# A change to a kernel

A Trainium2 kernel in raw Bass. Each change is traced through the code before it is run; then its result is given, and at the end why.

## The inputs

From the reference program:

~~~python
D_MODEL = 1024
BATCH = 1
SEQ = 128
DEPTH = 2
DEC_BATCH = 1
DEC_SEQ = 512
PAST_LEN = 128
GRID_W = 64
HEAD_DIM = 64
H_A = 4
H_B = 8
H_C = 8
KV_C = 2
NA_KH = 8
NA_KW = 16
ROPE_THETA = 10000.0
N_EXPERTS = 16
N_GROUPS = 4
EXPERTS_PER_GROUP = N_EXPERTS // N_GROUPS
TOP_K = 2
D_EXPERT = 256
Q_BLOCK = 128
N_BRANCH = 3
BRANCH_W = H_B * HEAD_DIM
LN_EPS = 1e-5
RMS_EPS = 1e-6
IN_SPLITS = (2 * H_A * HEAD_DIM, 2 * H_A * HEAD_DIM, H_A * 2 * HEAD_DIM,
             H_B * HEAD_DIM, H_B * HEAD_DIM, H_B * HEAD_DIM,
             H_C * HEAD_DIM, KV_C * HEAD_DIM, KV_C * HEAD_DIM)
V_PIECES = (2, 5, 8)
kernel_name = 'hybrid_diffusion_parallel_mixer_step'
~~~

The reference program's inputs, by name, type and shape:

~~~text
x_prompt: float32 [1, 128, 1024]
x_sample: float32 [1, 512, 1024]
c: float32 [1, 1024]
cache_a_k: float32 [1, 2, 128, 2, 4, 64]
cache_a_v: float32 [1, 2, 128, 4, 128]
cache_b_k: float32 [1, 2, 128, 8, 64]
cache_b_v: float32 [1, 2, 128, 8, 64]
cache_c_k: float32 [1, 2, 128, 2, 64]
cache_c_v: float32 [1, 2, 128, 2, 64]
c_ctx: float32 [1024]
w_mod: float32 [2, 1024, 6144]
b_mod: float32 [2, 6144]
w_in: float32 [2, 1024, 3840]
w_gate: float32 [2, 1024, 3072]
b_gate: float32 [2, 3072]
lam: float32 [2, 4, 64]
a_subln: float32 [2, 128]
rpb: float32 [2, 8, 15, 31]
c_qnorm: float32 [2, 64]
c_knorm: float32 [2, 64]
w_br: float32 [2, 3, 512, 1024]
w_o: float32 [2, 1024, 1024]
ln_g: float32 [2, 2, 1024]
ln_b: float32 [2, 2, 1024]
w_router: float32 [1024, 16]
router_bias: float32 [16]
moe_w1: float32 [2, 16, 1024, 256]
moe_w3: float32 [2, 16, 1024, 256]
moe_w2: float32 [2, 16, 256, 1024]
~~~

## The kernel

This version passes the check below. Parts that the changes do not touch are left out, as marked.

~~~python
import math
import numpy as np
import concourse.bass as bass
from concourse import mybir
from contextlib import ExitStack
D = 1024
KB = D // 128
DEPTH = 2
LAT = 4
NT = LAT + 1
CTX = LAT
TOK = NT * 128
LTOK = LAT * 128
HD = 64
NE = 16
# ... lines 16 to 53 left out
NB = NE + 1
# ... lines 55 to 113 left out
def build_kernel(nc, A, OUT):
    f32, bf16, u32, i32 = mybir.dt.float32, mybir.dt.bfloat16, mybir.dt.uint32, mybir.dt.int32
    ALU, ACT, AX = mybir.AluOpType, mybir.ActivationFunctionType, mybir.AxisListType
    ctx = ExitStack()
    def sb(name, shape):
        return ctx.enter_context(nc.sbuf_tensor(name, shape, f32))
    sems = []
    def sem(name):
        s = ctx.enter_context(nc.semaphore(name))
        sems.append(s)
        return s
    with ctx:
# ... lines 126 to 151 left out
        idx = ctx.enter_context(nc.sbuf_tensor("idx", [128, NE + 1], u32))
        yrow = ctx.enter_context(nc.sbuf_tensor("yrow", [128, 2, NT], u32))
        ovi = ctx.enter_context(nc.sbuf_tensor("ovi", [128, EXTRA + 1], i32))
        small_i = sb("small_i", [128, 2])
# ... lines 156 to 163 left out
        def area(start, size):
            return R[:, start:start + size]
# ... lines 166 to 181 left out
        squares = area(9728, 1024).rearrange("p (s n) -> p s n", s=2)
        gain_cos = area(11264, 512).rearrange("p (w t d) -> p w t d", w=2, t=LAT)
# ... lines 184 to 190 stand in the diff
        yg = area(10240, 512)
        h2 = area(13824, 2048).rearrange("p (s n) -> p s n", s=2)
        SH = area(15872, 2048).rearrange("p (v n) -> p v n", v=2)
        SC = area(24064, 2048).rearrange("p (v n) -> p v n", v=2)
        route = area(11264, 20 * NT * NE).rearrange("p (a t e) -> p a t e", a=20, t=NT)
# ... lines 196 to 198 left out
        G2 = area(15872, 2048).rearrange("p (v n) -> p v n", v=2)
        zf = zT[:].rearrange("p k t -> p (k t)")
        xg = zf[:, 0:3072].rearrange("p (s n) -> p s n", s=3)
        xgT = zf[:, 3072:5120].rearrange("p (s k t) -> p s k t", s=2, k=KB)
        ysb = area(0, 2048).rearrange("p (s n) -> p s n", s=2)
# ... lines 204 to 209 stand in the diff
        rowsF = area(0, 2048).rearrange("p (a n) -> p a n", a=2)
        def flat(bank, n):
            return ps[:, bank:bank + 2, :].rearrange("p b n -> p (b n)")[:, 0:n]
# ... lines 213 to 238 left out
        pe_rt, pe_h, pe_e = sem("router_ready"), sem("hidden_ready"), sem("expert_ready")
        v_chain = sem("dve_chain")
# ... lines 241 to 243 left out
        mrow_out = sem("mod_rows_stored")
        g1_in, g_in, g2_in = sem("first_gate_loaded"), sem("modulation_rows_loaded"), sem("second_gate_loaded")
# ... lines 246 to 253 stand in the diff
        v_rinv, v_prow, v_oev, v_anorm = sem("rinv_ready"), sem("probs_normed"), sem("o_kept"), sem("diff_out_normed")
# ... lines 255 to 260 stand in the diff
        v_gain, g_x = sem("gain_applied"), sem("offset_added")
        v_lam, v_x = sem("lambda_dots"), sem("x_final")
# ... lines 263 to 269 left out
            def step(self, ins, s, wait=True):
                ins.then_inc(s, 1)
                self.n[s.num] = self.n.get(s.num, 0) + 1
                if wait:
                    self.eng.wait_ge(s, self.n[s.num])
# ... lines 275 to 281 left out
        QU = [i for i, (br, c, t) in enumerate(PU) if CHUNK_TYPE[c] != "v"]
        def by_dve(c, t):
            return c in (6, 7) or (c in (0, 1) and t < LAT)
        DU = [i for i, (br, c, t) in enumerate(PU) if by_dve(c, t)]
        AU = [i for i, (br, c, t) in enumerate(PU) if not by_dve(c, t) or c in (6, 7)]
# ... lines 287 to 306 left out
        def chunk_banks(c):
            br, kind, i, n = c
# ... lines 309 to 362 left out
        def mod_columns(ch, src):
            cols = modcol[:].rearrange("p (j b) v -> p j b v", b=4)
            biased = bmod[:, 0:16].rearrange("p (j b) -> p j b", b=4).unsqueeze(3).to_broadcast([128, STRIPS, 4, 2])
            ch.step(nc.vector.tensor_tensor(cols, src.rearrange("p (b j v) -> p j b v", b=4, v=2), biased, ALU.add), v_chain)
            shift, scale = modcol[:, 0:KB, :], modcol[:, KB:2 * KB, :]
            ch.step(nc.vector.tensor_scalar(scale, scale, 1.0, None, ALU.add), v_chain)
            term = small[:, 40:56].rearrange("p (k v) -> p k v", v=2)
            gain, offset = (lncol[:, a, :].unsqueeze(2).to_broadcast([128, KB, 2]) for a in range(2))
            ch.step(nc.vector.tensor_tensor(term, scale, offset, ALU.mult), v_chain)
            ch.step(nc.vector.tensor_tensor(shift, shift, term, ALU.add), v_chain)
            ch.step(nc.vector.tensor_tensor(scale, scale, gain, ALU.mult), v_mod)
        y_all = A["y_rows"].rearrange("b p n -> (b p) n")
        def fetch_outputs(pool, t):
            for k, Y in enumerate((Y1, Y2)):
                pool.indirect_dma_start(out=Y[:, t, :], out_offset=None, in_=y_all,
                                        in_offset=bass.IndirectOffsetOnAxis(ap=yrow[:, k, t:t + 1], axis=0)).then_inc(yt_in[t], 16)
        def fetch_and_scale(pool, ch):
            for t in range(4):
                fetch_outputs(pool, t)
            scale_power(pool, ch, 0)
# ... lines 383 to 400 stand in the diff
            pieces, n_pieces = STREAM[layer], len(STREAM[layer])
            last_layer = layer + 1 == DEPTH
            tail_slots = [slot_of(layer, i) for i in range(n_pieces - 3, n_pieces)]
            with nc.Block() as block:
                @block.sync
                def _(sp):
                    if layer == 0:
                        sp.dma_start(cs[:], A["cs"]).then_inc(cs_in, 16)
                        sp.dma_start(sel[:], A["sel"]).then_inc(sel_in, 16)
# ... lines 410 to 414 left out
                    def load(i, lay, at):
                        s = slot_of(layer, i)
                        sp.dma_start(ring[:, s, :], A["wall"][lay, at]).then_inc(full[s], 16)
                    if layer:
                        for t in range(NT):
                            sp.wait_ge(yt_in[t], 32)
# ... lines 421 to 438 left out
                def _(pool):
                    ch = Chain(pool)
                    if layer == 0:
                        ch.step(nc.gpsimd.memset(half[:], -0.5), g_half)
                        pool.wait_ge(pe_mod, 1)
                        pool.dma_start(zf[:, 0:256 + 2 * NT], A["counting"]).then_inc(count_in, 16)
                        for n, t in names:
                            pool.dma_start(t[:], A[n]).then_inc(consts_in, 16)
# ... lines 447 to 451 left out
                    def load_bias(b):
                        pool.dma_start(WB[:], A["bias"][layer, 2 * b:2 * b + 2].rearrange("s p r u -> p s r u")).then_inc(bias_in, 16)
# ... lines 454 to 463 left out
                    for br in range(3):
# ... lines 465 to 467 left out
                        elif layer:
                            for t in range(NT):
                                pool.wait_ge(a_n, t + 1)
                            pool.dma_start(A["x_state"].rearrange("t p n -> p t n"), x[:]).then_inc(x_out, 16)
                        pool.dma_start(KT[:, 0:ns, 640:768], A["cache_kT"][layer, br][:, 0:ns, :]).then_inc(cache_k_in, 16)
                        pool.dma_start(V[:, 5, 0:vw], A["cache_v"][layer, br][:, 0:vw]).then_inc(cache_v_in, 16)
# ... lines 474 to 482 left out
                        for c in CHUNKS[br]:
# ... lines 484 to 502 left out
                            if typ in ("v", "kv"):
                                pool.wait_ge(a_copy, AU.index(i) + 1)
                                pool.dma_start(OUT[("av", "bv", "cv")[br]][layer], V[:, CTX, 0:vw]).then_inc(new_v_out, 16)
# ... lines 506 to 517 left out
                    pool.dma_start(rows[:], A["rows"][layer]).then_inc(rows_in, 16)
                    pool.wait_ge(mrow_out, 16 * 2 * STRIPS)
                    def spread(dst, q, s):
                        for v in range(2):
                            pool.dma_start(dst[:, v, :], A["mrows"][v, q].partition_broadcast(128)).then_inc(s, 16)
                    spread(G1, 0, g1_in)
                    spread(SH, 1, g_in)
                    spread(SC, 2, g_in)
                    if not last_layer:
                        pool.wait_ge(v_z, 3 * KB)
                        pool.dma_start(par[:], A["par"][layer + 1]).then_inc(next_par_in, 16)
                    for t in range(NT):
                        pool.wait_ge(v_lnv, (NT if layer else 0) + t + 1)
                        ch.step(nc.gpsimd.tensor_tensor(lnst[:, t, 15:16], small[:, 32 + t:33 + t], half[:, 0:1], ALU.pow), g_rs)
                    def gather(e, s):
                        pool.indirect_dma_start(out=xg[:, s, :], out_offset=None, in_=A["h_rows"],
# ... lines 534 to 546 stand in the diff
                    pool.wait_ge(rows_in, 16)
                    if layer == 0:
# ... lines 549 to 556 left out
                    pool.wait_ge(g2_in, 32)
                    for s in range(3):
                        pool.wait_ge(xg_in[s], 16 * len(range(s, NB, 3)))
                    pool.dma_reset(all_sems)
                @block.tensor
                def _(pe):
                    piece, owed, waited = [0], [0], set()
                    by_pe = [i for i in range(n_pieces) if not summed_by_dve(layer, i)]
                    def take(kind, j=0):
                        i = by_pe[piece[0] + j]
                        assert pieces[i][1][0] == kind, (pieces[i], kind)
# ... lines 568 to 849 left out
                    def transpose_h2(t):
                        pe.wait_ge(v_h2, t + 1)
# ... lines 852 to 904 left out
                    last.then_inc(pe_rank, 1)
                    def fill_slots(e):
# ... lines 907 to 911 left out
                        last.then_inc(pe_idx, 1)
                    def transpose_tokens(e):
                        pe.wait_ge(xg_in[e % 3], 16 * (e // 3 + 1))
                        if e:
                            pe.wait_ge(a_xg, e)
# ... lines 917 to 919 left out
                        last.then_inc(pe_xg, 1)
# ... lines 921 to 925 left out
                                          xgT[:, e % 2, k, :], k == 0, k == KB - 1, frees=k < KB - 1)
                        return last
# ... lines 928 to 934 stand in the diff
                                last = mm(ps[:, 4 + n, :], he[:, e % 2, m, :], w[:, m, 512 * n:512 * n + 512], m == 0, m == 1, frees=False)
                        last.then_inc(pe_e, 1)
# ... lines 937 to 939 left out
                    for e in range(NB):
                        pe.wait_ge(a_xg, e + 1)
# ... lines 942 to 944 left out
                        if e + 1 < NB:
# ... lines 946 to 954 left out
                        if e + 3 < NB:
                            fill_slots(e + 3)
                    expert_out(NB - 1, take("w2"))
# ... lines 958 to 960 left out
                def _(act):
# ... lines 962 to 975 left out
                    def store_mod(g):
                        for j in range(STRIPS):
                            q, half_row = divmod(STRIPS * (g - 1) + j, 2)
                            act.dma_start(A["mrows"][:, q, 512 * half_row:512 * half_row + 512], modraw[32 * j:32 * j + 2, :]).then_inc(mrow_out, 16)
                        n_stored[0] += 1
                    def modulate(t):
                        v = int(t == CTX)
                        for k in range(KB // 2 if layer else KB):
# ... lines 984 to 988 left out
                            ch.step(nc.scalar.activation(hT[:, k, 128 * t:128 * t + 128], src, ACT.Identity, scale=modcol[:, KB + k, v:v + 1],
                                                         bias=modcol[:, k, v:v + 1]), a_hT)
                    def norm_tile(t):
                        act.wait_ge(v_nmr, t + 1)
                        ch.step(nc.scalar.activation(x[:, t, :], x[:, t, :], ACT.Identity, scale=lnst[:, t, 15:16], bias=lnst[:, t, 14:15]), a_n)
                    if layer == 0:
                        act.dma_start(ident[:], A["ident"]).then_inc(ident_in, 16)
                        for t in range(NT):
                            act.dma_start(x[:, t, :], A["x"][t]).then_inc(xt_in[t], 16)
                        act.dma_start(par[:], A["par"][0]).then_inc(par_in, 16)
                        act.wait_ge(cs_in, 16)
                        ch.step(nc.scalar.activation(cexp, cs[:], ACT.Exp, scale=-1.0), a_cs)
                        for t in range(NT):
                            act.wait_ge(pe_xT, 2 * t + 2)
                            ch.step(nc.scalar.copy(hT[:, :, 128 * t:128 * t + 128], flat(4 * (t % 2), 1024).rearrange("p (k n) -> p k n", k=KB)), a_raw)
                        keep_mod(6)
                        act.wait_ge(v_mod, 1)
                        modulate(CTX)
# ... lines 1007 to 1014 stand in the diff
                        if q >= 2:
                            act.wait_ge(pe_tp, q - 1)
# ... lines 1017 to 1019 left out
                    def keep_unit(q):
# ... lines 1021 to 1024 left out
                        if CHUNK_TYPE[c] == "q":
                            ch.step(nc.scalar.activation(QT[:, :, 128 * t:128 * t + 128], src, ACT.Copy, scale=HD ** -0.5), a_qk)
                        else:
                            ch.step(nc.scalar.copy(KT[:, 0:nb, 128 * t:128 * t + 128], src), a_qk)
                    def project(br):
                        for c in CHUNKS[br]:
# ... lines 1031 to 1038 stand in the diff
                                    act.wait_ge(pe_acc, i + 1)
                                    if br == 2:
                                        q = QU.index(i)
# ... lines 1042 to 1044 left out
                                        ch.step(nc.scalar.activation(squares[:, q % 2, 0:n], ps[:, bank_of(i), 0:n], ACT.Square), a_raw_c)
                                        ins = nc.scalar.copy(raw[:, q % 2, 0:n], ps[:, bank_of(i), 0:n])
# ... lines 1047 to 1052 left out
                                    elif CHUNK_TYPE[c] in ("v", "kv"):
                                        if t == CTX and br:
# ... lines 1055 to 1060 left out
                                    if c != 6:
                                        ch.step(nc.scalar.copy(dst, src), a_copy)
# ... lines 1063 to 1077 left out
                    def gates(br, hs):
                        for h in hs:
# ... lines 1080 to 1087 left out
                            ch.step(nc.scalar.activation(sg[br][:, m, 320 * part:320 * part + 320], ps[:, 6 + part, 0:320], ACT.Tanh,
                                                         scale=0.5, bias=bgate[:, 8 * br + m:8 * br + m + 1]), a_sg)
# ... lines 1090 to 1132 left out
                    for br in range(3):
                        project(br)
                        attend(br)
                        if layer == 0 and br == 0:
                            for lo in range(NE + 1, NE + EXTRA, 4):
                                n = min(4, NE + EXTRA - lo)
                                act.dma_start(A["y_rows"][lo:lo + n], A["x"][0:n]).then_inc(y_init, 16)
                    def keep_h2(t):
                        act.wait_ge(v_h2, t + 1)
                        act.dma_start(A["h_rows"][128 * t:128 * t + 128, :], h2[:, t % 2, :]).then_inc(h_out[t % 2], 16)
                        act.wait_ge(pe_hT, t + 1)
                        ch.step(nc.scalar.copy(hT[:, :, 128 * t:128 * t + 128], flat(6, 1024).rearrange("p (k t) -> p k t", k=KB)), a_h2T)
                    act.wait_ge(v_z, 3 * KB)
                    for t in range(NT):
                        act.dma_start(x[:, t, :], (A["x_state"] if layer else A["x"])[t]).then_inc(xt_in[t], 16)
# ... lines 1148 to 1150 left out
                    ch.step(nc.scalar.activation(route[:, 0].rearrange("p t e -> p (t e)"), ps[:, 5, 0:NT * NE], ACT.Exp, scale=-1.0), a_rt)
                    if not last_layer:
                        keep_mod(1)
                    def keep_tokens(e):
                        act.wait_ge(pe_xg, e + 1)
# ... lines 1156 to 1178 stand in the diff
                def _(dve):
                    ch = Chain(dve)
                    V_ = nc.vector
                    def lambdas():
# ... lines 1183 to 1185 left out
                        ch.step(V_.reduce_sum(small[:, 0:2], lp, axis=AX.X), v_lam)
# ... lines 1187 to 1191 left out
                    def negated_mean(t):
                        dve.wait_ge(g_rs, t + 1)
                        ch.step(V_.tensor_scalar(lnst[:, t, 14:15], lnst[:, t, 12:13], lnst[:, t, 15:16], -1.0, ALU.mult, ALU.mult), v_nmr)
                    def modulate_half(t):
                        v = int(t == CTX)
# ... lines 1197 to 1219 left out
                        dve.wait_ge(consts_in, 16 * len(names))
                    else:
# ... lines 1222 to 1228 stand in the diff
                                add_outputs(ch, t)
                            if t:
                                modulate_half(t - 1)
                    def rope(dst, src, cos, sin, nh, s):
                        c = cos.unsqueeze(1).to_broadcast([128, nh, HD])
# ... lines 1234 to 1237 left out
                        for a in range(2):
                            sa = sn[:, :, a].unsqueeze(1).to_broadcast([128, nh, HD // 2])
                            ch.step(V_.tensor_tensor(tb[:, :, :, a], sp2[:, :, :, 1 - a], sa, ALU.mult), v_chain)
                        ch.step(V_.tensor_tensor(dst, dst, tb.rearrange("p h i b -> p h (i b)"), ALU.add), s)
                    def gain_tables():
                        for n, w in enumerate((qnw, knw)):
                            ch.step(V_.tensor_tensor(gain_cos[:, n], cosT[:], w.unsqueeze(1).to_broadcast([128, LAT, HD]), ALU.mult), v_chain)
                            w2 = w.rearrange("p (i b) -> p i b", b=2)
                            s2, g2 = (a.rearrange("p t (i b) -> p t i b", b=2) for a in (sinT[:], gain_sin[:, n]))
                            for a in range(2):
                                ch.step(V_.tensor_tensor(g2[:, :, :, a], s2[:, :, :, a],
                                                         w2[:, :, 1 - a].unsqueeze(1).to_broadcast([128, LAT, HD // 2]), ALU.mult), v_chain)
                    def mean_squares(n, w):
                        ch.step(V_.tensor_tensor(tmpB[:, 0:n * w], tmpA[:, 0:n * w], tmpA[:, 0:n * w], ALU.mult), v_chain)
                        ch.step(V_.reduce_sum(small[:, 0:n], tmpB[:, 0:n * w].rearrange("p (h d) -> p h d", h=n), axis=AX.X), v_chain)
# ... lines 1253 to 1477 left out
                    def op2(dst, a, b, op):
                        ch.step(V_.tensor_tensor(dst, a, b, op), v_chain)
                    def wide(a, n):
                        return a.to_broadcast([128, NT, n])
                    score, selv, m_, val, one, two = (plane(k) for k in range(6))
# ... lines 1483 to 1487 left out
                    T = [tiny(k) for k in range(8)]
# ... lines 1489 to 1495 left out
                    def first_best(dst, v, idx, n, tmp, top):
# ... lines 1497 to 1500 left out
                        op2(dst, tmp, wide(top, n), ALU.is_equal)
                    top = T[7][:, :, 0:1]
                    first_best(T[0], T[4], eidx[:, NE - 4:NE], 4, T[1], top)
                    ch.step(V_.tensor_scalar(T[1], T[0], -FAR, FAR, ALU.mult, ALU.add), v_chain)
                    m4 = m_.rearrange("p t (g e) -> p t g e", g=4)
                    op2(m4, grp, T[1].unsqueeze(3).to_broadcast([128, NT, 4, 4]), ALU.add)
                    first_best(one, m_, eidx[:], NE, val, top)
                    ch.step(V_.scalar_tensor_tensor(m_, one, 3 * FAR, m_, ALU.mult, ALU.add), v_chain)
                    first_best(two, m_, eidx[:], NE, val, top)
                    both, w_, rank1, rk1, er = (plane(k) for k in (6, 7, 8, 9, 11))
                    ch.step(V_.tensor_tensor(selbf[:], one, two, ALU.add), v_rt)
                    op2(both, one, two, ALU.add)
                    dve.wait_ge(pe_rank, 1)
                    rank = ps[:, 4, 0:NT * NE].rearrange("p (t e) -> p t e", t=NT)
                    ch.step(V_.scalar_tensor_tensor(rk1, rank, 1.0, both, ALU.add, ALU.mult), v_chain)
                    def slot_onehot(e):
                        if e >= 2:
                            dve.wait_ge(pe_idx, e - 1)
                        if e == NE:
                            further_ranks(ch, 0)
                            ch.step(V_.tensor_tensor(hot[:, e % 2], route[:, 13, :, 0:1].to_broadcast([128, NT, 128]),
                                                     iota1[:].unsqueeze(1).to_broadcast([128, NT, 128]), ALU.is_equal), v_hot)
                            return
                        ch.step(V_.tensor_tensor(hot[:, e % 2], rk1[:, :, e:e + 1].to_broadcast([128, NT, 128]),
                                                 iota1[:].unsqueeze(1).to_broadcast([128, NT, 128]), ALU.is_equal), v_hot)
                    def slot_tokens(e):
# ... lines 1527 to 1532 stand in the diff
                    slot_tokens(1)
                    slot_onehot(2)
                    slot_tokens(2)
                    slot_onehot(3)
# ... lines 1537 to 1543 stand in the diff
                    ch.step(V_.tensor_scalar(rank1, rank, 1.0, None, ALU.add), v_rank)
                    nb = BLOCKS - 1
                    ch.step(V_.tensor_scalar(thr[:, 0:nb], iota1[:, 0:nb], 128.0, 1.0, ALU.mult, ALU.add), v_chain)
                    op2(flag.rearrange("p (e b) -> p e b", b=nb), n_e.unsqueeze(2).to_broadcast([128, NE, nb]),
                        thr[:, 0:nb].unsqueeze(1).to_broadcast([128, NE, nb]), ALU.is_gt)
# ... lines 1549 to 1556 left out
                    op2(t0, a.unsqueeze(1).to_broadcast([128, EXTRA, 64]), iota1[:, 0:EXTRA].unsqueeze(2).to_broadcast([128, EXTRA, 64]), ALU.is_equal)
                    op2(t0, t0, flag.unsqueeze(1).to_broadcast([128, EXTRA, 64]), ALU.mult)
                    c3 = code.rearrange("p (e b) -> p e b", b=nb)
                    for k in range(2):
                        if k == 0:
                            ch.step(V_.tensor_scalar(c3, ebase[:, 1, :].unsqueeze(2).to_broadcast([128, NE, nb]), 3.0, None, ALU.mult), v_chain)
                        else:
                            op2(c3, thr[:, 0:nb].unsqueeze(1).to_broadcast([128, NE, nb]), thr[:, 0:nb].unsqueeze(1).to_broadcast([128, NE, nb]), ALU.max)
                            ch.step(V_.tensor_scalar(c3, c3, -1.0, None, ALU.add), v_chain)
                        op2(t1, t0, code.unsqueeze(1).to_broadcast([128, EXTRA, 64]), ALU.mult)
                        ch.step(V_.reduce_sum(ovf[:, k, 0:EXTRA].unsqueeze(2), t1, axis=AX.X), v_chain)
# ... lines 1568 to 1572 left out
                    ch.step(V_.tensor_scalar(delta, delta, float(NE - 1), 128.0, ALU.add, ALU.mult), v_chain)
                    op2(er, rank1, ebase[:, 0, :].unsqueeze(1).to_broadcast([128, NT, NE]), ALU.add)
                    ch.step(V_.tensor_scalar(rank1, rank1, 128.0, None, ALU.is_gt), v_chain)
                    op2(rank1, rank1, delta.unsqueeze(1).to_broadcast([128, NT, NE]), ALU.mult)
                    op2(er, er, rank1, ALU.add)
# ... lines 1578 to 1597 stand in the diff
                            slot_tokens(e + 3)
                        if e == 2:
                            for k in (5, 6):
                                ch.step(V_.tensor_scalar(rows[:, k, :], rows[:, k, :], ALPHA, None, ALU.mult), v_G)
                        if 3 <= e < 3 + NT:
# ... lines 1603 to 1611 stand in the diff
                with nc.Fori(1, n_extra) as j:
                    with nc.Block() as block:
                        @block.sync
                        def _(sp):
                            first = sp.value_load(ovi[0:1, bass.ds(j, 1)], min_val=0, max_val=3 * (NE - 1))
                            for n, s in enumerate(tail_slots):
                                sp.dma_start(ring[:, s, :], A["wall"][layer, first + (MOE0 + n)]).then_inc(full[s], 16)
                            for s in tail_slots:
                                sp.wait_ge(full[s], 16)
                        @block.gpsimd
                        def _(pool):
# ... lines 1623 to 1629 stand in the diff
                            pe.wait_ge(v_hot, 1)
                            for t in range(NT):
                                last = nc.tensor.matmul(ps[:, 6, 0:2], hot[:, 0, t, :], tokid[:, t, :], start=t == 0, stop=t == NT - 1)
                            last.then_inc(pe_idx, 1)
# ... lines 1634 to 1637 left out
                            last.then_inc(pe_xg, 1)
                            pe.wait_ge(a_xg, 1)
                            for n, s in enumerate(tail_slots[0:2]):
# ... lines 1641 to 1653 left out
                            last.then_inc(pe_e, 1)
                        @block.scalar
                        def _(act):
                            act.wait_ge(pe_xg, 1)
# ... lines 1658 to 1666 stand in the diff
                        def _(dve):
                            ch = Chain(dve)
                            further_ranks(ch, bass.ds(j, 1))
                            ch.step(nc.vector.tensor_tensor(hot[:, 0], route[:, 13, :, 0:1].to_broadcast([128, NT, 128]),
                                                            iota1[:].unsqueeze(1).to_broadcast([128, NT, 128]), ALU.is_equal), v_hot)
# ... lines 1672 to 1681 stand in the diff
            def _(sp):
                sp.dma_start(rowsF[:], A["last_rows"]).then_inc(rows_in, 16)
# ... lines 1684 to 1693 left out
            def _(act):
                ch = Chain(act)
                def squares(t):
# ... lines 1697 to 1713 stand in the diff
                    ch.step(nc.vector.tensor_scalar(small[:, 32 + t:33 + t], lnst[:, t, 13:14], 1.0 / D, LN_EPS, ALU.mult, ALU.add), v_lnv)
                def scaled(t):
                    ch.step(nc.vector.scalar_tensor_tensor(x[:, t, :], x[:, t, :], lnst[:, t, 14:15], rowsF[:, 0, :], ALU.add, ALU.mult), v_chain)
                    dve.wait_ge(g_rs, t + 1)
                    ch.step(nc.vector.scalar_tensor_tensor(x[:, t, :], x[:, t, :], lnst[:, t, 15:16], rowsF[:, 1, :], ALU.mult, ALU.add), v_x)
# ... lines 1719 to 1753 left out
def lay_out(i):
    f = np.float32
    L = DEPTH
# ... lines 1757 to 1823 left out
    rows = np.empty((L, 8, D), f)
# ... lines 1825 to 1828 left out
        rows[l, 3], rows[l, 4] = gain, offset
        rows[l, 5], rows[l, 6] = i["ln_g"][l, 0], i["ln_b"][l, 0]
        rows[l, 7] = i["b_mod"][l, 5 * D:6 * D]
# ... lines 1832 to 1859 left out
def kernel(**inputs):
# ... lines 1861 to 1864 left out
    nc = bacc.Bacc("TRN2", target_bir_lowering=False, num_devices=1)
    A = {k[3:]: nc.dram_tensor(k, v.shape, f32, kind="ExternalInput").ap() for k, v in arrays.items()}
# ... lines 1867 to 1872 stand in the diff
    OUT = {k: nc.dram_tensor("out_" + k, s, f32, kind="ExternalOutput").ap() for k, s in shapes.items()}
    build_kernel(nc, A, OUT)
    r = run_bass_kernel_spmd(nc, [arrays], core_ids=[0]).results[0]
    y = r["out_y"].reshape(TOK, D)
    ys = np.empty((LTOK, D), np.float32)
    ys[positions()] = y[:LTOK]
    return (y[LTOK:][None], ys[None],
# ... lines 1880 to 1882 left out
~~~

## The check

Each version is built for the chip and then run in the instruction-level simulator with its race detector on. The run must end, and the outputs must be finite and agree with the reference within bounds. A version can fail by a data race, a semaphore race, a deadlock, NaN or inf, wrong values, a read of memory that it has not written, or a refusal by the build. The simulator fills memory that was never written with NaN and refuses most reads of bytes that still belong to an earlier tile.

## Change 1, to the kernel above

~~~diff
--- before.py
+++ after.py
@@ -184,7 +184,6 @@
         gain_sin = area(11776, 512).rearrange("p (w t d) -> p w t d", w=2, t=LAT)
         cexp = area(18176, KB * 32).rearrange("p (k n) -> p k n", k=KB)
         lnst = area(26112, 16 * NT).rearrange("p (t a) -> p t a", t=NT)
-        wts = area(26112 + 16 * NT, 2 * NT).rearrange("p (k t) -> p k t", k=2)
         x = area(18944, 5120).rearrange("p (t n) -> p t n", t=NT)
         rows = area(0, 8192).rearrange("p (a n) -> p a n", a=8)
         G1 = area(8192, 2048).rearrange("p (v n) -> p v n", v=2)
@@ -204,6 +203,10 @@
         he = area(2048, 512).rearrange("p (s m t) -> p s m t", s=2, m=2)
         sig = area(2560, 256).rearrange("p (m t) -> p m t", m=2)
         hot = area(10240, 640).bitcast(bf16).rearrange("p (s t n) -> p s t n", s=2, t=NT)
+        slot_w = area(2816, NB * NE).rearrange("p (b e) -> p b e", b=NB)
+        extra_w = area(2816 + NB * NE, NE + 1)
+        in_ctx = area(2816 + NB * NE + 32, 2 * NB).rearrange("p (v b) -> p v b", v=2)
+        gsel = [area(4096, 1024), area(17920, 1024)]
         Y1 = zf.rearrange("p (t n) -> p t n", t=NT)
         Y2 = area(8704, 5120).rearrange("p (t n) -> p t n", t=NT)
         ps = ctx.enter_context(nc.psum_tensor("ps", [128, 8, 512], f32))
@@ -246,8 +249,8 @@
         h_out, y_out = [sem("expert_inputs_stored_0"), sem("expert_inputs_stored_1")], [sem("expert_outputs_stored_0"), sem("expert_outputs_stored_1")]
         xg_in = [sem(f"tokens_gathered_{s}") for s in range(3)]
         yt_in = [sem(f"outputs_gathered_{t}") for t in range(NT)]
-        a_xg, a_y, a_ln = sem("expert_input_kept"), sem("expert_output_kept"), sem("x_scaled")
-        a_w, pe_rank, pe_idx, pe_xg = sem("first_output_weighed"), sem("ranks_counted"), sem("slots_filled"), sem("tokens_transposed")
+        a_xg, a_ln = sem("expert_input_kept"), sem("x_scaled")
+        pe_rank, pe_idx, pe_xg = sem("ranks_counted"), sem("slots_filled"), sem("tokens_transposed")
         v_h2, v_rt, v_hot, v_idx, v_nmr = sem("h2_ready"), sem("chosen_ready"), sem("slot_onehot_ready"), sem("slot_tokens_ready"), sem("mean_ready")
         v_yrow, v_ov = sem("output_rows_ready"), sem("extra_blocks_ready")
         v_mod, v_unit, v_bias, v_max = sem("mod_columns_ready"), sem("unit_normed"), sem("scores_moved"), sem("max_ready")
@@ -255,6 +258,8 @@
         v_sq, v_z, v_G, v_ln = sem("squares_summed"), sem("z_ready"), sem("gate_rows_kept"), sem("x_normed")
         v_rank = sem("ranks_kept")
         v_pt = sem("third_chunk_kept")
+        v_w, w_out, wg_in = sem("weights_ready"), sem("weights_stored"), [sem(f"slot_weights_gathered_{n}") for n in range(3)]
+        a_gsel, v_y = sem("latent_gate_taken"), sem("expert_output_kept")
         between_in = sem("values_between_tiles_copied")
         v_lnv, v_he = sem("variance_ready"), sem("expert_hidden_kept")
         v_sum, g_gated = sem("outputs_summed"), sem("outputs_gated")
@@ -383,18 +388,26 @@
             fetch_outputs(pool, 4)
             for t in range(1, NT):
                 scale_power(pool, ch, t)
-        def weigh(act, ch, t):
-            act.wait_ge(yt_in[t], 32)
-            ch.step(nc.scalar.activation(Y1[:, t, :], Y1[:, t, :], ACT.Copy, scale=wts[:, 0, t:t + 1]), a_w)
-        def combine(dve, ch, t):
-            dve.wait_ge(a_w, t + 1)
-            ch.step(nc.vector.scalar_tensor_tensor(Y1[:, t, :], Y2[:, t, :], wts[:, 1, t:t + 1], Y1[:, t, :], ALU.mult, ALU.add), v_chain)
+        def first_outputs(dve, ch, t):
+            dve.wait_ge(yt_in[t], 32)
+            ch.step(nc.vector.tensor_tensor(x[:, t, :], x[:, t, :], Y1[:, t, :], ALU.add), v_chain)
         def add_outputs(ch, t):
-            ch.step(nc.vector.tensor_tensor(Y1[:, t, :], Y1[:, t, :], G2[:, int(t == CTX), :], ALU.mult), v_chain)
-            ch.step(nc.vector.tensor_tensor(x[:, t, :], x[:, t, :], Y1[:, t, :], ALU.add), v_chain)
+            ch.step(nc.vector.tensor_tensor(x[:, t, :], x[:, t, :], Y2[:, t, :], ALU.add), v_chain)
             for n in range(2):
                 half_stats(ch, t, n)
             whole_stats(ch, t)
+        def slot_gate(act, ch, e, n):
+            act.wait_ge(v_G, n)
+            ch.step(nc.scalar.activation(gsel[e % 2], G2[:, 0, :], ACT.Copy, scale=in_ctx[:, 1, e:e + 1]), a_gsel)
+        def gate_output(ch, e, w, s):
+            ch.step(nc.vector.scalar_tensor_tensor(gsel[e % 2], G2[:, 1, :], in_ctx[:, 0, e:e + 1], gsel[e % 2], ALU.mult, ALU.add), v_chain)
+            ch.step(nc.vector.scalar_tensor_tensor(ysb[:, e % 2, :], flat(4, 1024), w, gsel[e % 2], ALU.mult, ALU.mult), s)
+        def extra_weight(ch):
+            ch.step(nc.vector.tensor_tensor(extra_w[:, 0:NE], slot_w[:, NE, :], route[:, 12, 0, :], ALU.mult), v_chain)
+            ch.step(nc.vector.reduce_sum(extra_w[:, NE:NE + 1], extra_w[:, 0:NE], axis=AX.X), v_chain)
+        def context_flags(ch, e):
+            for v, op in enumerate((ALU.is_ge, ALU.is_lt)):
+                ch.step(nc.vector.tensor_scalar(in_ctx[:, v, e:e + 1], small_i[:, 0:1], float(LTOK), None, op), v_chain)
         names = [("cosT", cosT), ("sinT", sinT),
                  ("mask", mask), ("wr", wr), ("rbias", rbias), ("eidx", eidx), ("iota1", iota1), ("ebase", ebase)]
         for layer in range(DEPTH):
@@ -534,13 +547,22 @@
                                                 in_offset=bass.IndirectOffsetOnAxis(ap=idx[:, e:e + 1], axis=0)).then_inc(xg_in[s], 16)
                     pool.wait_ge(h_out[0], 16 * ((NT + 1) // 2))
                     pool.wait_ge(h_out[1], 16 * (NT // 2))
+                    def gather_weights(e):
+                        pool.indirect_dma_start(out=slot_w[:, e, :], out_offset=None, in_=A["comb"],
+                                                in_offset=bass.IndirectOffsetOnAxis(ap=idx[:, e:e + 1], axis=0)).then_inc(wg_in[e % 3], 16)
                     for e in range(NB):
                         pool.wait_ge(v_idx, e + 1)
                         if e >= 3:
                             pool.wait_ge(pe_xg, e - 2)
                         gather(e, e % 3)
-                    pool.wait_ge(v_h2, NT)
-                    spread(G2, 3, g2_in)
+                        if e == 2:
+                            pool.wait_ge(v_h2, NT)
+                            spread(G2, 3, g2_in)
+                            pool.wait_ge(w_out, 16)
+                        for n in range(3) if e == 2 else range(e, e + (e > 2)):
+                            gather_weights(n)
+                    for n in range(3):
+                        pool.wait_ge(wg_in[n], 16 * len(range(n, NB, 3)))
                     for s in (cache_k_in, cache_v_in):
                         pool.wait_ge(s, 48)
                     pool.wait_ge(bias_in, 16 * 4)
@@ -928,7 +950,7 @@
                     def expert_out(e, w):
                         pe.wait_ge(v_he, e + 1)
                         if e:
-                            pe.wait_ge(a_y, e)
+                            pe.wait_ge(v_y, e)
                         w = w.rearrange("p (m n) -> p m n", m=2)
                         for n in range(2):
                             for m in range(2):
@@ -1007,8 +1029,6 @@
                         gate_lambda()
                     else:
                         gate_lambda()
-                        weigh(act, ch, 0)
-                        weigh(act, ch, 1)
                         norm_tile(0)
                         modulate(0)
                     def tok_free(q):
@@ -1031,8 +1051,6 @@
                             for t in range(NT):
                                 i = PU.index((br, c, t))
                                 if layer and i + 1 < NT:
-                                    if t + 2 < NT:
-                                        weigh(act, ch, t + 2)
                                     norm_tile(t + 1)
                                     modulate(t + 1)
                                 if i in AU:
@@ -1156,23 +1174,24 @@
                         if e >= 2:
                             act.wait_ge(pe_h, e - 1)
                         ch.step(nc.scalar.copy(xgT[:, e % 2].rearrange("p k t -> p (k t)"), flat(2, 1024)), a_xg)
-                    def keep_output(e):
-                        act.wait_ge(pe_e, e + 1)
-                        if e >= 2:
-                            act.wait_ge(y_out[e % 2], 16 * (e // 2))
-                        ch.step(nc.scalar.copy(ysb[:, e % 2, :], flat(4, 1024)), a_y)
+                    def store_output(e):
+                        act.wait_ge(v_y, e + 1)
                         act.dma_start(A["y_rows"][e], ysb[:, e % 2, :]).then_inc(y_out[e % 2], 16)
                     keep_tokens(0)
+                    act.wait_ge(v_w, 1)
+                    act.dma_start(A["comb"].rearrange("(t p) e -> p t e", p=128), route[:, 7]).then_inc(w_out, 16)
+                    gates_ready = 2 + 10 + 2 + (2 if layer else 0)
                     for e in range(NB):
                         if e + 1 < NB:
                             keep_tokens(e + 1)
-                        if e:
-                            keep_output(e - 1)
                         act.wait_ge(pe_h, e + 1)
                         if e:
                             act.wait_ge(v_he, e)
                         ch.step(nc.scalar.activation(sig.rearrange("p m t -> p (m t)"), ps[:, e % 2, 0:256], ACT.Tanh, scale=0.5), a_esg)
-                    keep_output(NB - 1)
+                        if e:
+                            store_output(e - 1)
+                        slot_gate(act, ch, e, gates_ready)
+                    store_output(NB - 1)
                     for s in range(2):
                         act.wait_ge(y_out[s], 16 * len(range(s, NB, 2)))
                 @block.vector
@@ -1222,7 +1241,7 @@
                         lambdas()
                         for t in range(NT + 1):
                             if t < NT:
-                                combine(dve, ch, t)
+                                first_outputs(dve, ch, t)
                             if t:
                                 negated_mean(t - 1)
                             if t < NT:
@@ -1527,6 +1546,7 @@
                         dve.wait_ge(pe_idx, e + 1)
                         ch.step(V_.reduce_sum(small_i[:, 0:1], ps[:, 6, 0:2], axis=AX.X), v_chain)
                         ch.step(V_.tensor_copy(idx[:, e:e + 1], small_i[:, 0:1]), v_idx)
+                        context_flags(ch, e)
                     slot_onehot(0)
                     slot_tokens(0)
                     slot_onehot(1)
@@ -1537,7 +1557,7 @@
                     op2(w_, both, score, ALU.mult)
                     ch.step(V_.reduce_sum(top, w_, axis=AX.X), v_chain)
                     ch.step(V_.reciprocal(top, top), v_chain)
-                    op2(w_, w_, wide(top, NE), ALU.mult)
+                    ch.step(V_.tensor_tensor(w_, w_, wide(top, NE), ALU.mult), v_w)
                     n_e, thr = ovq[:, 0, 0:NE], ovq[:, 1, :]
                     flag, pos, pos2, code = (ovq[:, k, :] for k in range(2, 6))
                     ch.step(V_.tensor_scalar(n_e, ps[:, 4, 256:256 + NE], 1.0, None, ALU.add), v_chain)
@@ -1578,20 +1598,33 @@
                     for k, hot1 in enumerate((one, two)):
                         op2(val, er, hot1, ALU.mult)
                         ch.step(V_.reduce_sum(T[0][:, :, 0:1], val, axis=AX.X), v_chain)
-                        ch.step(V_.tensor_copy(yrow[:, k, :], T[0][:, :, 0]), v_chain)
-                        op2(val, w_, hot1, ALU.mult)
-                        ch.step(V_.reduce_sum(wts[:, k, :].unsqueeze(2), val, axis=AX.X), v_yrow)
+                        ch.step(V_.tensor_copy(yrow[:, k, :], T[0][:, :, 0]), v_yrow)
                     if not last_layer:
                         dve.wait_ge(next_par_in, 16)
                         dve.wait_ge(pe_ext, 1 + (layer == 0))
                         mod_columns(ch, ps[:, 4, 384:416])
+                    def keep_output(e):
+                        dve.wait_ge(wg_in[e % 3], 16 * (e // 3 + 1))
+                        if e == NE:
+                            extra_weight(ch)
+                        dve.wait_ge(a_gsel, e + 1)
+                        dve.wait_ge(pe_e, e + 1)
+                        if e >= 2:
+                            dve.wait_ge(y_out[e % 2], 16 * (e // 2))
+                        gate_output(ch, e, slot_w[:, e, e:e + 1] if e < NE else extra_w[:, NE:NE + 1], v_y)
                     for e in range(NB):
+                        if e:
+                            keep_output(e - 1)
                         dve.wait_ge(a_esg, e + 1)
                         bank = ps[:, e % 2, :].rearrange("p (j m t) -> p j m t", j=2, m=2)
                         ch.step(V_.scalar_tensor_tensor(sig, sig, 1.0, bank[:, 0], ALU.add, ALU.mult), v_chain)
                         if e >= 2:
                             dve.wait_ge(pe_e, e - 1)
                         ch.step(V_.scalar_tensor_tensor(he[:, e % 2], sig, 0.5, bank[:, 1], ALU.mult, ALU.mult), v_he)
+                        if e == 0:
+                            dve.wait_ge(g2_in, 32)
+                            for v in range(2):
+                                ch.step(V_.tensor_tensor(G2[:, v, :], G2[:, v, :], rows[:, 7, :], ALU.add), v_G)
                         if e + 3 < NB:
                             if e + 4 < NB:
                                 slot_onehot(e + 4)
@@ -1603,9 +1636,7 @@
                             t = e - 3
                             ch.step(V_.scalar_tensor_tensor(x[:, t, :], x[:, t, :], lnst[:, t, 12:13], rows[:, 5, :], ALU.subtract, ALU.mult), v_chain)
                             ch.step(V_.scalar_tensor_tensor(x[:, t, :], x[:, t, :], lnst[:, t, 15:16], rows[:, 6, :], ALU.mult, ALU.add), v_x)
-                    dve.wait_ge(g2_in, 32)
-                    for v in range(2):
-                        ch.step(V_.tensor_tensor(G2[:, v, :], G2[:, v, :], rows[:, 7, :], ALU.add), v_G)
+                    keep_output(NB - 1)
             n_extra = nc.values_load(ovi[0:1, EXTRA:EXTRA + 1], min_val=0, max_val=EXTRA)
             nc.all_engine_barrier(sems_to_clear=all_sems)
             with nc.If(n_extra > 1):
@@ -1623,7 +1654,10 @@
                             pool.wait_ge(v_idx, 1)
                             pool.indirect_dma_start(out=xg[:, 0, :], out_offset=None, in_=A["h_rows"],
                                                     in_offset=bass.IndirectOffsetOnAxis(ap=idx[:, NE:NE + 1], axis=0)).then_inc(xg_in[0], 16)
+                            pool.indirect_dma_start(out=slot_w[:, NE, :], out_offset=None, in_=A["comb"],
+                                                    in_offset=bass.IndirectOffsetOnAxis(ap=idx[:, NE:NE + 1], axis=0)).then_inc(wg_in[0], 16)
                             pool.wait_ge(xg_in[0], 16)
+                            pool.wait_ge(wg_in[0], 16)
                             pool.dma_reset(all_sems)
                         @block.tensor
                         def _(pe):
@@ -1658,9 +1692,9 @@
                             nc.scalar.copy(xgT[:, 0].rearrange("p k t -> p (k t)"), flat(2, 1024)).then_inc(a_xg, 1)
                             act.wait_ge(pe_h, 1)
                             nc.scalar.activation(sig.rearrange("p m t -> p (m t)"), ps[:, 0, 0:256], ACT.Tanh, scale=0.5).then_inc(a_esg, 1)
-                            act.wait_ge(pe_e, 1)
-                            nc.scalar.copy(ysb[:, 0, :], flat(4, 1024)).then_inc(a_y, 1)
-                            act.wait_ge(a_y, 1)
+                            act.wait_ge(v_G, 1)
+                            nc.scalar.activation(gsel[NE % 2], G2[:, 0, :], ACT.Copy, scale=in_ctx[:, 1, NE:NE + 1]).then_inc(a_gsel, 1)
+                            act.wait_ge(v_y, 1)
                             act.dma_start(A["y_rows"][NE + j], ysb[:, 0, :]).then_inc(y_out[0], 16)
                             act.wait_ge(y_out[0], 16)
                         @block.vector
@@ -1672,10 +1706,17 @@
                             dve.wait_ge(pe_idx, 1)
                             ch.step(nc.vector.reduce_sum(small_i[:, 0:1], ps[:, 6, 0:2], axis=AX.X), v_chain)
                             ch.step(nc.vector.tensor_copy(idx[:, NE:NE + 1], small_i[:, 0:1]), v_idx)
+                            for v, op in enumerate((ALU.is_ge, ALU.is_lt)):
+                                ch.step(nc.vector.tensor_scalar(in_ctx[:, v, NE:NE + 1], small_i[:, 0:1], float(LTOK), None, op), (v_chain, v_G)[v])
                             dve.wait_ge(a_esg, 1)
                             bank = ps[:, 0, :].rearrange("p (j m t) -> p j m t", j=2, m=2)
                             ch.step(nc.vector.scalar_tensor_tensor(sig, sig, 1.0, bank[:, 0], ALU.add, ALU.mult), v_chain)
                             ch.step(nc.vector.scalar_tensor_tensor(he[:, 0], sig, 0.5, bank[:, 1], ALU.mult, ALU.mult), v_he)
+                            dve.wait_ge(wg_in[0], 16)
+                            extra_weight(ch)
+                            dve.wait_ge(a_gsel, 1)
+                            dve.wait_ge(pe_e, 1)
+                            gate_output(ch, NE, extra_w[:, NE:NE + 1], v_y)
                     nc.all_engine_barrier(sems_to_clear=all_sems)
         with nc.Block() as block:
             @block.sync
@@ -1697,17 +1738,13 @@
                     act.wait_ge(v_nmr, t + 1)
                     ch.step(nc.scalar.activation(Y2[:, t, :], x[:, t, :], ACT.Square, bias=lnst[:, t, 14:15], accum_out=lnst[:, t, 13:14]), a_n)
                 for t in range(NT):
-                    weigh(act, ch, t)
-                    if t:
-                        squares(t - 1)
-                squares(NT - 1)
+                    squares(t)
             @block.vector
             def _(dve):
                 ch = Chain(dve)
                 def summed(t):
-                    combine(dve, ch, t)
-                    ch.step(nc.vector.tensor_tensor(Y1[:, t, :], Y1[:, t, :], G2[:, int(t == CTX), :], ALU.mult), v_chain)
-                    ch.step(nc.vector.scalar_tensor_tensor(x[:, t, :], x[:, t, :], 1.0, Y1[:, t, :], ALU.mult, ALU.add, accum_out=lnst[:, t, 12:13]), v_chain)
+                    first_outputs(dve, ch, t)
+                    ch.step(nc.vector.scalar_tensor_tensor(x[:, t, :], x[:, t, :], 1.0, Y2[:, t, :], ALU.mult, ALU.add, accum_out=lnst[:, t, 12:13]), v_chain)
                     ch.step(nc.vector.tensor_scalar(lnst[:, t, 14:15], lnst[:, t, 12:13], -1.0 / D, None, ALU.mult), v_nmr)
                 def variance(t):
                     dve.wait_ge(a_n, t + 1)
@@ -1867,6 +1904,7 @@
     A["x_state"] = nc.dram_tensor("x_state", (NT, 128, D), f32, kind="Internal").ap()
     A["h_rows"] = nc.dram_tensor("h_rows", (TOK, D), f32, kind="Internal").ap()
     A["y_rows"] = nc.dram_tensor("y_rows", (NE + EXTRA, 128, D), f32, kind="Internal").ap()
+    A["comb"] = nc.dram_tensor("comb", (TOK, NE), f32, kind="Internal").ap()
     A["mrows"] = nc.dram_tensor("mrows", (2, 4, D), f32, kind="Internal").ap()
     shapes = {"y": (NT, 128, D), "ak": (DEPTH, 128, 512), "av": (DEPTH, 128, 512), "bk": (DEPTH, 128, 512),
               "bv": (DEPTH, 128, 512), "ck": (DEPTH, 128, 128), "cv": (DEPTH, 128, 128)}
~~~

### Trace

1. Hunks in order.
 - `wts` is dropped.
 - `slot_w` (area 2816..3088), `extra_w` (3088..3105), `in_ctx` (3120..3154) and `gsel` (4096..5120 and 17920..18944) are added.
 - Semaphores `a_y` and `a_w` go; `v_w`, `w_out`, `wg_in[0..2]`, `a_gsel` and `v_y` come.
 - `weigh`/`combine` become `first_outputs`; `add_outputs` adds Y2 directly. `slot_gate`, `gate_output`, `extra_weight` and `context_flags` are new.
 - Pool: G2 spread moves to e == 2, a `w_out` wait and `gather_weights` are added, with final `wg_in` waits.
 - PE: `expert_out` waits `v_y` instead of `a_y`.
 - ACT: `keep_output` becomes `store_output`, a `comb` store and `slot_gate` are added, and the `weigh` calls go.
 - DVE: flags per block, `v_w`, `v_yrow` moved to the copy, `keep_output`, and the G2 bias moved to e == 0.
 - Extra loop: the same work for one block. Final block: combines without weights. DRAM `comb` (640, 16) is added.

2. Areas. `rows` row n covers 1024n..1024n+1023. So `slot_w` lies on the end of row 2 and 16 words of row 3, `in_ctx` in row 3, `gsel[0]` on row 4 exactly. `sig` ends at 2816 where `slot_w` begins. Rows 5, 6 and 7 start at 5120 and stay intact for the later `rows[:, 5..7, :]` reads. Does a weight gather hit rows 2 and 3 while h2 is still being formed? Pool runs `pool.wait_ge(v_h2, NT)` before the first `gather_weights`, which closes it for reads made on DVE before its `v_h2` steps. `gsel[1]` starts where G2 ends (17920) and stops where `x` starts (18944); its named overlap `cexp` is read at the layer's beginning. Other tenants of these words may stand in omitted lines.

3. `comb`. DVE writes `w_` (plane 7) with `v_w`; ACT waits `v_w` 1 and stores `route[:, 7]`, shape [128,5,16], into `(t p) e` rows, incrementing `w_out` by 16; pool waits 16 before gathering. All 640 rows are written, so token ids 0..639 are in bounds. Empty slots sum to token 0, also a written row. DVE reached `v_w` without waiting for G2 or for an ACT step behind it in the printed lines, so no cycle shows there.

4. Flags. `small_i` is f32 and is read after its waited reduction. `in_ctx[:, 0]` is token >= 512, `[:, 1]` token < 512. Could ACT read `in_ctx[:, 1, e]` too early, since every `slot_gate` waits the same `v_G` count? Blocks 0..2 are flagged before the DVE loop, so ahead of the G2 adds. Block 3 is flagged in DVE trip 0, and ACT trip 3 has waited `v_he` 3 from trip 2. Block 16 is flagged in trip 13, before `v_he` 16. Closed by `act.wait_ge(v_he, e)`.

5. `v_G`: `gates_ready` is 14 in layer 0 and 16 in layer 1. It requires 12 and 14 earlier steps; most of those are in omitted lines. The two ALPHA steps come only at e == 2, so a total too high by two would deadlock: ACT slot_gate(0) would need trip 2, while DVE trip 1 needs `a_gsel` 1. The literal sum 2 + 10 + 2 + 2 is consistent with counted gate rows, but the count cannot be formed from the printed lines and carries no finding.

6. Loop by hand for deadlock.
 - Trip 0: ACT gives `a_esg` 1 before `slot_gate`; DVE gives `v_he` 1, waits `g2_in` 32, adds G2, then flags block 3. Pool's spread needs `v_idx` 3 and `v_h2` 5, both earlier. It is not blocked by the later `w_out` wait.
 - Trip 1: DVE `keep_output(0)` needs `wg_in[0]` 16, `a_gsel` 1, `pe_e` 1. ACT gives `a_esg` 2 before waiting `v_y` 1 in `store_output(0)`.
 - Trip 8: DVE needs `pe_e` 8; PE `expert_out(7)` needs `v_he` 8 and `v_y` 7, both before this point.
 - Last: `keep_output(16)` needs `pe_e` 17, then ACT stores block 16. No cycle in the printed waits.

7. Buffers. `gsel[e % 2]` is rewritten by ACT for e after `store_output(e-1)` waited `v_y` e, so DVE's use for e-2 is over. `ysb` is rewritten for e = 2 after `y_out[0]` 16, for 16 after 128. PE rewrites banks 4 and 5 for e after `v_y` e, which follows DVE's read of them. `gate_output` has one PSUM tensor input, `flat(4, 1024)`, with an SBUF scalar and tensor, both starting at partition 0; legal by the Trainium skill's PSUM rules.

8. `wg_in`. Pool increments with `.then_inc(wg_in[e % 3], 16)`; DVE waits `dve.wait_ge(wg_in[e % 3], 16 * (e // 3 + 1))`. So gathers 0, 3, 6 share one semaphore. Is gather 0 known complete when gather 3 is issued? Pool at e = 3 waits `v_idx` 4 and `pe_xg` 1. `v_idx` 4 comes from DVE trip 0, while the first DVE wait on `wg_in[0]` is in trip 1. `pe_xg` 1 proves that token gather `xg_in[0]` landed, a DMA issued before the weight gather, with another semaphore. Neither observes weight gather 0. Pool itself waits on `wg_in` only after its loop.

9. Does a later wait rescue it? For e = 4, `v_idx` 5 comes from trip 1, where `keep_output(0)` was done; needed is gather 1, waited in trip 2. Middle, e = 9: `v_idx` 10 comes from trip 6, after `keep_output(5)`; needed is gather 6, waited in trip 7. Last, e = 16: `v_idx` 17 is from trip 13, after `keep_output(12)`; needed is gather 13, waited in trip 14. Counting the waits on `wg_in` alone, the order is short by one block every time. From e = 6 on, `pe_xg` shows a token gather queued behind the weight gather.

10. Consequence. With gathers 0 and 3 in flight together, `wg_in[0] >= 16` can be met by some of gather 0's engine increments plus some of gather 3's. The Trainium skill's DMA page warns of exactly this: two DMAs in flight sharing one semaphore let a wait pass before the first has fully landed. The token gathers avoid it, since `pe_xg` e-2 implies that `xg_in` for e-3 was waited. A semaphore race exists at the first reuse, and `slot_w[:, 0, 0:1]` may be read unlanded as a sequel.

11. Remaining places. In the extra loop `wg_in[0]` has one gather per trip, waited by pool and DVE, then cleared at the barrier; `gsel[0]` and `ysb[:, 0]` match NE % 2 = 0; `v_G` 1 follows both flags. `extra_weight` depends on `route[:, 12, 0, :]` being the block's expert one-hot, written in an omitted line. In the final block ACT's Square overwrites `Y2[:, t]` after `v_nmr` t+1, after DVE's add read it. `yt_in[t]` is waited at its full 32.

12. Weighing. The arithmetic, buffer reuse and wait graph hold in the printed lines. The ordering gap on `wg_in` is present in both layers at e = 3 whatever the timing of the data, since no printed wait links the two increments. The forecast is that the race detector reports a semaphore race on `slot_weights_gathered_0`, before any value is compared. The doubt is whether the detector treats gathers of one pool queue as ordered, and the unseen `v_G` count.

Verdict before the run: it fails with a semaphore race (chance of passing: 27 in 100).

### Result

The version failed with a semaphore race.

~~~text
SemaphoreRace: DVE (I-7604) waits for semaphore $209 slot_weights_gathered_0 >= 16, which can be met by Pool (I-560) (incremented it to 16) and also by Pool (I-574) (incremented it to 32): on hardware the wait may pass after either.
~~~

## Why change 1 failed

Another version passed the same check. Against the failing version:

~~~diff
--- before.py
+++ after.py
@@ -548,6 +548,8 @@
                     pool.wait_ge(h_out[0], 16 * ((NT + 1) // 2))
                     pool.wait_ge(h_out[1], 16 * (NT // 2))
                     def gather_weights(e):
+                        if e >= 3:
+                            pool.wait_ge(v_y, e - 2)
                         pool.indirect_dma_start(out=slot_w[:, e, :], out_offset=None, in_=A["comb"],
                                                 in_offset=bass.IndirectOffsetOnAxis(ap=idx[:, e:e + 1], axis=0)).then_inc(wg_in[e % 3], 16)
                     for e in range(NB):
~~~

The change sends the weight gathers of blocks 0, 3, 6 and so on to one semaphore through `.then_inc(wg_in[e % 3], 16)`. At e = 3, Pool waits for `v_idx` 4 and `pe_xg` 1. DVE gives `v_idx` 4 in its trip 0, while its first wait on `wg_in[0]` stands in `keep_output(0)` of trip 1. `pe_xg` 1 shows only that token gather 0 landed on `xg_in[0]`. So gather 3 can be issued before anyone has seen weight gather 0 finish, and the wait for 16 can be met by either. Likely I-560 is gather 0, I-574 gather 3 and I-7604 the wait in `keep_output(0)`.

The same gap of one block recurs at e = 4. The token gathers reuse `xg_in` in the same way but are protected, because `pe_xg` e-2 follows PE's wait on token gather e-3.

The repair line `pool.wait_ge(v_y, e - 2)` cures the fault: `v_y` e-2 comes at the end of `keep_output(e - 3)`, which has waited for that gather's full count.

The rule comes from the message, and the Trainium skill's DMA page supports it: with two DMAs in flight on one semaphore, early engine increments of the second can fill the first's count. A chip could therefore read unlanded rows of `slot_w`; not run.

The trace in hindsight. The forecast was right. Steps 8 to 10 decided it: gather 3 is issued with nothing having observed weight gather 0.

Step 9 has one remark that is false of Pool's own wait: "From e = 6 on, `pe_xg` shows a token gather queued behind the weight gather". At e = 6, `pe_xg` 4 shows token gather 3, which Pool issued just before weight gather 3, the one in question. It therefore says even less than the step granted, and the finding at e = 3 stands.

Step 5 left the `v_G` count open because of omitted lines. The passing version keeps those waits, so the count is settled. The doubt in step 12 about gathers of one Pool queue is settled too: the checker did not accept their order. Step 11 left the writing of `route[:, 12, 0, :]` to an omitted line.

To carry over. When a new DMA stream rotates over a few semaphores, check for each reuse that the issuer is ordered after a wait for the previous DMA on that same semaphore; the completion, on another semaphore, of a neighbouring DMA that was issued before it does not show it.
